# A change to a kernel

A Trainium2 kernel in raw Bass. Each change is traced through the code before it is run; then its result is given, and at the end why.

## The inputs

From the reference program:

~~~python
D_MODEL = 1024
BATCH = 1
SEQ = 256
DEPTH = 2
HEAD_DIM = 64
CHUNK = 64
FOX_HEADS = 4
FOX_BLOCK = 128
GLA_HEADS = 4
GLA_LOWRANK = 16
GLA_TAU = 16.0
RET_HEADS = 4
ROPE_THETA = 10000.0
SSD_HEADS = 8
SSD_GROUPS = 2
SSD_STATE = 64
SSD_CONV = 4
SSD_INNER = SSD_HEADS * HEAD_DIM
SSD_CONV_CH = SSD_INNER + 2 * SSD_GROUPS * SSD_STATE
FOX_W = FOX_HEADS * HEAD_DIM
GLA_W = GLA_HEADS * HEAD_DIM
RET_W = RET_HEADS * HEAD_DIM
N_BRANCH = 4
FFN_HIDDEN = ((8 * D_MODEL + 3 * 256 - 1) // (3 * 256)) * 256
NORM_EPS = 1e-6
IN_SPLITS = (FOX_W, FOX_W, FOX_W, FOX_HEADS,
             GLA_W, GLA_W, GLA_W, GLA_LOWRANK, GLA_W,
             RET_W, RET_W, RET_W, RET_W,
             SSD_INNER, SSD_CONV_CH, SSD_HEADS,
             N_BRANCH * D_MODEL)
N_IN = sum(IN_SPLITS)
N_BRANCHES = 4
BRANCH_WIDTH = D_MODEL // N_BRANCHES
MOBA_HEADS = 4
MOBA_HEAD_DIM = BRANCH_WIDTH // MOBA_HEADS
MOBA_BLOCK = 256
MOBA_TOPK = 3
Q_BLOCK = 128
CONV_WIDTH = 3
DIFF_HEADS = 4
def setup_inputs(seed=0):
    out = dict(first_inputs(seed))
    for name, value in second_inputs(seed + 1).items():
        if name != "x":
            out[name + "_2"] = value
    return out
def setup_inputs(seed=0):
    import zlib
    import numpy as np
    out = dict(_drawn_inputs(seed))
    spreads = {}
    factors = {'fox_qn': 3.825,
     'fox_kn': 5.695,
     'gla_norm': 2.858,
     'ret_norm': 2.851,
     'ssd_conv_b': 3.059,
     'diff_lambda_2': 2.89,
     'ssd_norm': 2.985,
     'diff_subln_g_2': 3.668,
     'pool_scale_2': 2.999,
     'ffn_norm_g_2': 2.861}
    for name, (base, spread) in spreads.items():
        noise = np.random.default_rng([zlib.crc32(name.encode()), seed]).standard_normal(out[name].shape)
        drawn = base * np.exp(spread * noise) if base else spread * noise
        out[name] = jnp.asarray(drawn.astype(out[name].dtype))
    for name, factor in factors.items():
        out[name] = (out[name] * factor).astype(out[name].dtype)
    return out
~~~

## The kernel

This version passes the check below. Parts that the changes do not touch are left out, as marked.

~~~python
import math
from contextlib import ExitStack
import numpy as np
import concourse.bass as bass
from concourse import mybir
F32 = mybir.dt.float32
F32R = mybir.dt.float32r
I32 = mybir.dt.int32
U32 = mybir.dt.uint32
ALU = mybir.AluOpType
ACT = mybir.ActivationFunctionType
AX = mybir.AxisListType.X
P = 128
D = 1024
S = 256
KT = D // P
NT = S // P
# ... lines 18 to 22 left out
NE = 8
MORE = (2 * S) // (P + 1)
JOBS = NE + MORE + 1
FB = 256
RAW = 6
HI = 3
# ... lines 29 to 37 left out
def constants():
    a = np.arange(P)
    j, t = a[:, None], a[None, :]
    parts = [
# ... lines 42 to 49 left out
        ("half", (j // 64 == np.arange(2)[None]) * 1.0),
        ("halfs", (j // 64 == np.arange(2)[None]) * 0.125),
        ("quarter", (j // 32 == np.arange(4)[None]) * 32 ** -0.5),
# ... lines 53 to 58 stand in the diff
    for name, m in parts:
        CST[name] = (at, m.shape[1])
        at += m.shape[1]
    return np.concatenate([m.astype(np.float32) for _, m in parts], 1)
def identity():
    return np.eye(P, dtype=np.float32)
# ... lines 65 to 101 left out
    at, out = 0, []
# ... lines 103 to 123 left out
    J = wa.shape[1] // FB
# ... lines 125 to 166 left out
def program(nc, a, out, stop=99):
    ctx = ExitStack()
    with ctx:
# ... lines 170 to 175 left out
        def sb(name, shape, dtype=F32, at=None):
            size = int(np.prod(shape[1:])) * 4
            if at is None:
                at = top[0]
                top[0] += size + (-size) % 32
                assert top[0] <= base + room, (name, top[0] - base, room)
            return nc.alloc_sbuf_tensor_at(name, shape, dtype, offset=at)
        ring_at = top[0]
        raw = sb("raw", [P, RAW, 2048])
        lo = sb("w_lo", [P, RAW, 2048], F32R, at=ring_at)
        hi = sb("w_hi", [P, HI, 2048], F32R)
# ... lines 187 to 189 left out
        u_at = top[0]
        u = sb("u", [P, NT, 4096])
        g_at = top[0]
        gates = sb("gates", [P, NT, 4096])
        ghi = sb("ghi", [P, 2, NT, P], F32R, at=u_at)
        glo = sb("glo", [P, 2, NT, P], F32R, at=u_at + 2048)
        silu = sb("silu", [P, NT, FB], at=u_at + 4096)
        gprod = sb("gprod", [P, NT, FB], at=u_at + 6144)
        pick = sb("pick", [P, NT, P], at=u_at + 8192)
        pick_g = sb("pick_g", [P, NT, P], at=u_at + 9216)
        pick_t = sb("pick_t", [P, NT, P], at=u_at + 10240)
        y = sb("y", [P, D], at=u_at + 11264)
        hrow = sb("hrow", [P, NT, D], at=g_at)
        rope_t = sb("rope_t", [P, 3, NT, 8, 32], at=g_at + 8192)
        sq = sb("sq", [P, NT, 512], at=g_at + 16384)
        fgain = sb("fgain", [P, D], at=g_at + 16384)
        NC = max(v[0] + v[1] for v in CST.values())
        cst = sb("cst", [P, NC])
        def C(name, lo_=0, n=None):
            at, w = CST[name]
            return cst[:, at + lo_:at + (w if n is None else lo_ + n)]
# ... lines 211 to 232 left out
        E = sb("E", [P, 6, 256])
# ... lines 234 to 273 left out
        i8f = sb("i8f", [P, NT, 2], at=u_at + 15552)
        lgT = sb("lgT", [NE, S], at=u_at + 20480)
        lg8 = sb("lg8", [P, NT, 8], at=u_at + 15616)
        top2 = sb("top2", [P, NT, 4], at=u_at + 15680)
        chosen = sb("chosen", [P, NT, 8], at=u_at + 15744)
        rank = sb("rank", [P, 3, 8], at=u_at + 15808)
        over = sb("over", [P, 4, 8], at=u_at + 15936)
# ... lines 281 to 294 stand in the diff
        free = [sem(f"bank_free{i}") for i in range(8)]
        raw_full = [sem(f"raw_full{i}") for i in range(RAW)]
        hi_ready = sem("hi_ready")
        lo_ready = sem("lo_ready")
        w_used = sem("w_used")
        half_done = sem("half_done")
        x_loaded, cst_loaded, par_loaded = sem("x_loaded"), sem("cst_loaded"), sem("par_loaded")
        narrow_rounded, narrow_split, glab_loaded = sem("narrow_rounded"), sem("narrow_split"), sem("glab_loaded")
        ident_loaded, bias_loaded = sem("ident_loaded"), sem("bias_loaded")
        par2_loaded, rows_out, bias_in, fgain_in, stored = (sem(n) for n in
            ("par2_loaded", "bias_rows_out", "bias_in", "final_gain_in", "stored"))
        narrow_loaded, tiles_set = sem("narrow_loaded"), sem("constant_tiles_set")
        setup_v, setup_s = sem("setup_vector"), sem("setup_scalar")
        norm_rstd, norm_h, norm_hi = sem("norm_rstd"), sem("norm_rows"), sem("norm_hi")
        silu_done, ghi_done = sem("silu_done"), sem("gated_hi")
        route_m, route_e = sem("route_max"), sem("route_exp")
        chosen_ready, routed = sem("chosen_ready"), sem("routed")
        router_rounded, router_split = sem("router_rounded"), sem("router_split")
# ... lines 313 to 318 stand in the diff
                     gla_prod=1, gla_p=4, gate_tanh=2, br_ss=3, br_rstd=3, y_gla=1, y_ret=1, rope=1, ret_decay=4,
# ... lines 320 to 323 left out
        T = {name: sem(name) for name in STEPS}
        def at(name, l, n=1):
            return l * STEPS[name] + n
        uses, fulls = [0] * 8, [0] * 8
        USE, FULL, CH, FFB, HALF = {}, {}, {}, {}, {}
        def claim(key, *banks, streamed=False):
            for b in banks:
                uses[b] += 1
                USE[key, b] = uses[b]
                if not streamed:
                    fulls[b] += 1
                    FULL[key, b] = fulls[b]
# ... lines 336 to 344 left out
        last_x = None
        for k in phases:
# ... lines 347 to 352 left out
            if k[0] in ("mix1", "mix2"):
# ... lines 354 to 370 left out
                last_x = [(b, USE[(k, "out"), b] + 1) for b in range(4)]
            else:
                J = FFJ[k[0]]
                FFB[k] = ffb
                if k[0] == "moe":
                    claim((k, "logits"), X[0])
                    claim((k, "router"), X[0])
                    claim((k, "rank"), X[1])
                    claim((k, "gather"), 2, 3)
# ... lines 380 to 393 stand in the diff
                        for t in range(NT):
                            claim((k, "U", j), 2 * (j % 2) + t, streamed=True)
                            claim((k, "T", j), 2 * (j % 2) + t)
# ... lines 397 to 400 left out
                    last_x = [(b, USE[(k, "D"), b] + 1) for b in X]
        END = c
        def use(key, b):
            return USE[key, b]
        def ev(key, b):
            return USE[key, b] + 1
        def fl(key, b):
            return FULL[key, b]
        def gbank(n, t):
            return 2 * (n % 2) + t
        def walk(eng, J, u0, tr, u1, dn, middle=None, late=lambda: None):
            u0(0, 0, 0)
            u1(0, 0, 1)
            u0(1, 0, 2)
            tr(0, 0)
            u1(1, 0, 3)
            dn(0, 0, 4)
            n = (J - 3) // 2
            def blocks(first, end):
                with eng.Fori(first, end) as it:
                    for j in (1, 2):
                        u0(j + 1, it, 2 + 3 * j)
                        tr(j, it)
                        u1(j + 1, it, 3 + 3 * j)
                        dn(j, it, 4 + 3 * j)
            if middle is None:
                blocks(0, n)
            else:
                blocks(0, n // 2)
                middle()
                blocks(n // 2, n)
            for j in range(1 + 2 * n, J - 1):
                u0(j + 1, 0, 2 + 3 * j)
                tr(j, 0)
                u1(j + 1, 0, 3 + 3 * j)
                dn(j, 0, 4 + 3 * j)
# ... lines 437 to 449 stand in the diff
        def _(sp):
            def fetch(c, src, e=0, per=0):
                if c >= RAW:
                    sp.wait_ge(w_used, c - RAW + 1 + per * e)
                sp.dma_start(raw[:, c % RAW, :], src).then_inc(raw_full[c % RAW], 16)
            for t in range(NT):
                sp.dma_start(x[:, t, :], a["x"][0, t * P:t * P + P, :]).then_inc(x_loaded, 16)
            for c in range(END - 2):
                if c == 2:
# ... lines 459 to 476 stand in the diff
            sp.wait_ge(stored, 16 * NT)
        @block.tensor
        def _(pe):
            mm = nc.tensor.matmul
            ident = ident_t[:, :]
            def tr(dst, src):
                return nc.tensor.transpose(dst, src, ident)
# ... lines 484 to 820 left out
            def feed_forward(k, J):
                c0 = CH[k]
                def up(j, it, c, half):
                    if j == 0:
                        for i in (2 * half, 2 * half + 1):
                            pe.wait_ge(free[X[i]], ev(("norm", k[1], k[0]), X[i]))
                    banks = [gbank(j, t) for t in range(NT)]
                    if half == 0:
                        for b in banks:
                            pe.wait_ge(free[b], use((k, "U", j), b) + 2 * it)
                    gemm_half(banks, c0 + c, 4 * half, half == 0, half == 1, it)
                def turn(j, it):
# ... lines 833 to 837 left out
                def down(j, it, c):
                    if j == 0:
                        for b in X:
                            pe.wait_ge(free[b], use((k, "D"), b))
                    for t in range(NT):
                        b = gbank(j, t)
                        pe.wait_ge(free[b], ev((k, "T", j), b) + 2 * it)
# ... lines 845 to 869 stand in the diff
                        pe.wait_ge(free[b], use((k, "U", j), b) + 2 * it + JU[b] * e)
                    if j == 0:
                        pe.wait_ge(free[2 + half], ev((k, "gather"), 2 + half) + JU[2 + half] * e)
                    s, h = (c0 + c) % RAW, (c0 + c) % HI
                    pe.wait_ge(lo_ready, c0 + c + 1 + 6 * it + per * e)
                    for m in range(4):
                        kt, w = 4 * half + m, slice(m * 512, m * 512 + 512)
                        mm(bank[b][:, :], xhi[:, kt, 0:P], hi[:, h, w], start=kt == 0, stop=False)
# ... lines 878 to 890 stand in the diff
                    tr(bank[b][:, 0:P], gprod[:, 0, 0:P])
                    tr(bank[b][:, P:2 * P], gprod[:, 0, P:2 * P]).then_inc(full[b], 1)
                def down(j, it, c):
# ... lines 894 to 912 stand in the diff
                    norm(k, ready)
# ... lines 914 to 917 left out
                else:
# ... lines 919 to 931 left out
                    last.then_inc(full[b], 1)
                    b = X[1]
                    pe.wait_ge(free[b], use((k, "rank"), b))
                    pe.wait_ge(chosen_ready, 1)
                    mm(bank[b][:, 0:8], C("triu"), chosen[:, 0, :], start=True, stop=True)
                    for o, m in ((8, "triu"), (16, "ones")):
# ... lines 938 to 947 stand in the diff
            def link(ins):
                links[0] += 1
                ins.then_inc(act_link, 1)
                act.wait_ge(act_link, links[0])
            def go(dst, src, f, **kw):
                return nc.scalar.activation(dst, src, f, **kw)
            def conv(c, it=0, eo=0, per=0):
                if c >= END and not per:
                    return
                act.wait_ge(raw_full[c % RAW], 16 * (c // RAW + 1) + 16 * it + 16 * (per // RAW) * eo)
                if c >= HI:
                    act.wait_ge(w_used, c - HI + 1 + 6 * it + per * eo)
                go(hi[:, c % HI, :], raw[:, c % RAW, :], ACT.Copy).then_inc(hi_ready, 1)
# ... lines 961 to 1022 left out
            def wait_full(key, b):
                act.wait_ge(full[b], fl(key, b))
# ... lines 1025 to 1169 left out
            def mixer(k):
                c0, l = CH[k], k[1]
                first = k[0] == "mix1"
# ... lines 1173 to 1187 left out
            def feed_forward(k, J):
                c0 = CH[k]
                def up_done(j, it, c):
# ... lines 1191 to 1194 left out
                def turn(j, it):
                    for t in range(NT):
                        b = gbank(j, t)
                        act.wait_ge(full[b], fl((k, "T", j), b) + it)
                        go(ghi[:, :, t, :], bank[b][:, 0:FB].rearrange("p (a b) -> p a b", a=2), ACT.Copy).then_inc(ghi_done, 1)
                walk(act, J, lambda j, it, c: conv(c0 + c + 2, it), turn, up_done, lambda j, it, c: conv(c0 + c + 2, it))
            def gathered(k, e):
                for i in range(2):
# ... lines 1203 to 1210 stand in the diff
                    go(silu[:, 0, :], bank[j % 2][:, 0:FB], ACT.Silu).then_inc(silu_done, 1)
                def turn(j, it):
# ... lines 1213 to 1223 stand in the diff
                    last = go(rot[:, i], ang[:, i], ACT.Sin)
                for l in range(L1):
                    go(heads8[:, l, 0:8], heads8[:, l, 0:8], ACT.Exp)
                go(lam[:, :, 0:2], lam[:, :, 0:2], ACT.Exp).then_inc(setup_s, 1)
# ... lines 1228 to 1235 left out
            for k, ready in zip(phases, XREADY):
# ... lines 1237 to 1243 left out
                else:
                    def normalised(t):
                        act.wait_ge(rows_gained, t + 1)
                        go(hrow[:, t, :], hrow[:, t, :], ACT.Copy, scale=nstat[:, 4 + t:5 + t]).then_inc(norm_h, 1)
                    normalised(0)
                    act.wait_ge(route_m, 1)
                    for t in range(NT):
                        last = go(top2[:, t, 0:1], m8[:, t, 1:2], ACT.Exp, bias=top2[:, t, 1:2])
                    last.then_inc(route_e, 1)
# ... lines 1253 to 1262 stand in the diff
        @block.vector
        def _(dve):
            links = [0]
            V = nc.vector
            def link(ins):
                links[0] += 1
                ins.then_inc(dve_link, 1)
                dve.wait_ge(dve_link, links[0])
            def conv(c, it=0, eo=0, per=0):
                if c >= END and not per:
                    return
                dve.wait_ge(hi_ready, c + 1 + 6 * it + per * eo)
                V.tensor_tensor(lo[:, c % RAW, :], raw[:, c % RAW, :], hi[:, c % HI, :].bitcast(F32),
                                ALU.subtract).then_inc(lo_ready, 1)
# ... lines 1277 to 1308 left out
            def wait_full(key, b):
                dve.wait_ge(full[b], fl(key, b))
# ... lines 1311 to 1646 left out
            def feed_forward(k, J):
                c0, f0 = CH[k], FFB[k]
                def up_done(j, it, c):
# ... lines 1650 to 1655 left out
                def turn(j, it):
# ... lines 1657 to 1662 left out
                for n in range(2):
                    if n == 0:
                        dve.wait_ge(half_done, HALF[k, "D"])
                    else:
                        dve.wait_ge(w_used, c0 + 3 * J)
                    for t in range(NT):
# ... lines 1669 to 1680 stand in the diff
                    dve.wait_ge(gather_hi, 2 * e + i + 1)
# ... lines 1682 to 1693 stand in the diff
                    V.tensor_tensor(gprod[:, 0, :], bank[j % 2][:, FB:2 * FB], silu[:, 0, :], ALU.mult).then_inc(free[j % 2], 1)
                def turn(j, it):
# ... lines 1696 to 1713 stand in the diff
                wait_full(key, b)
# ... lines 1715 to 1728 left out
                    last = V.tensor_scalar(chosen[:, t, :], C("experts"), i8f[:, t, 0:1], None, ALU.is_equal)
                link(last)
                for t in range(NT):
                    last = V.scalar_tensor_tensor(out=chosen[:, t, :], in0=C("experts"), scalar=i8f[:, t, 1:2], in1=chosen[:, t, :],
                                                  op0=ALU.is_equal, op1=ALU.add)
# ... lines 1734 to 1739 left out
                    V.tensor_scalar(gate8[:, t, :], C("experts"), i8f[:, t, 0:1], top2[:, t, 2:3], ALU.is_equal, ALU.mult)
                    last = V.tensor_scalar(lg8[:, t, :], C("experts"), i8f[:, t, 1:2], top2[:, t, 3:4], ALU.is_equal, ALU.mult)
# ... lines 1742 to 1746 left out
                dve.wait_ge(free[b], ev(key, b))
# ... lines 1748 to 1768 stand in the diff
                link(V.tensor_copy(posf[:, :], posi[:, :]))
# ... lines 1770 to 1810 left out
            for k in phases:
# ... lines 1812 to 1816 left out
                elif k[0] != "moe":
# ... lines 1818 to 1826 stand in the diff
            G = nc.gpsimd
            links = [0]
            def link(ins):
                links[0] += 1
                ins.then_inc(pool_link, 1)
                pool.wait_ge(pool_link, links[0])
# ... lines 1833 to 1883 left out
            def merge(k):
                l, name = k[1], "merged" if k[0] == "mix1" else "merged_b"
                for br in range(1, 3):
                    banks = (0, 1, 2, 3) if br % 2 == 0 else X
                    for t in range(NT):
                        for n in range(2):
                            b0, b = 2 * t + n, banks[2 * t + n]
                            if br == 1:
                                pool.wait_ge(free[b0], ev((k, "up", 0), b0))
                            else:
                                pool.wait_ge(T[name], at(name, l, 4 * (br - 2) + 2 * t + n + 1))
# ... lines 1895 to 1900 stand in the diff
                        pool.wait_ge(free[b], v)
                    pool.dma_start(biasT[:, :, :], bass.AP(scratch.tensor, 0, [[1, P], [384, 8], [1, S]])).then_inc(bias_in, 16)
# ... lines 1903 to 1906 left out
                elif k[0] == "norm" and k[2] == "moe":
                    for b, v in ready:
                        pool.wait_ge(free[b], v)
# ... lines 1910 to 1915 stand in the diff
                    pool.dma_start(glab[:, :], a["gla_b"][k[1]].partition_broadcast(P)).then_inc(glab_loaded, 16)
# ... lines 1917 to 1919 left out
                elif k[0] == "mix2":
                    merge(k)
# ... lines 1922 to 1930 stand in the diff
TWO_PI_2 = float(np.float32(2 * math.pi - 6.28125))
# ... lines 1932 to 1948 left out
    arrays.update(cst=constants(), ident=identity(), onehot=bias_buckets(), poolw=pool_matrices(), ones8=np.ones((1, 8), np.float32))
    arrays.update(par=parameter_block(inputs), narrow=narrow_block(inputs))
    for name in _PACKED:
        del arrays[name]
    arrays.update(wdense=dense_stream(inputs), wexpert=expert_stream(inputs))
# ... lines 1954 to 1961 left out
~~~

## The check

Each version is built for the chip and then run in the instruction-level simulator with its race detector on. The run must end, and the outputs must be finite and agree with the reference within bounds. A version can fail by a data race, a semaphore race, a deadlock, NaN or inf, wrong values, a read of memory that it has not written, or a refusal by the build. The simulator fills memory that was never written with NaN and refuses most reads of bytes that still belong to an earlier tile.

## Change 1, to the kernel above

~~~diff
--- before.py
+++ after.py
@@ -53,6 +53,7 @@
         ("experts", np.zeros((P, 1)) + np.arange(NE)[None]),
         ("countdown", np.zeros((P, 1)) + NE - np.arange(NE)[None]),
         ("slots", np.zeros((P, 1)) + np.arange(P)[None]),
+        ("tokens", np.arange(P)[:, None] + P * np.arange(NT)[None]),
         ("freq", np.zeros((P, 1)) + (np.float32(10000.0) ** (-np.arange(32, dtype=np.float32) / np.float32(32)))[None]),
     ]
     at = 0
@@ -281,14 +282,33 @@
         prod8 = sb("prod8", [P, 2 * NT, 8], at=u_at + 24576)
         jobtab = sb("jobtab", [P, 2 * NT, JOBS], at=u_at + 24576 + 128)
         jobpos, jobgate = jobtab[:, 0:NT], jobtab[:, NT:2 * NT]
+        xg = sb("xg", [P, D], at=u_at + 28672)
+        rows_i = sb("rows_i", [P, NT, 16], I32, at=u_at + 24960)
+        match = sb("match", [P, NT, 2, 8], at=u_at + 25088)
+        place = sb("place", [P, NT, 8], at=u_at + 25216)
+        beyond = sb("beyond", [P, NT, 8], at=u_at + 25280)
+        shift = sb("shift", [P, 8], at=u_at + 25344)
+        limit = sb("limit", [P, 1], at=u_at + 25376)
+        where_f = sb("where_f", [P, NT, 2], at=u_at + 25408)
+        where_i = sb("where_i", [P, NT, 2], I32, at=u_at + 25440)
+        back_f = sb("back_f", [P, NT, 2], at=u_at + 25472)
+        back_i = sb("back_i", [P, NT, 2], I32, at=u_at + 25504)
+        share_w = sb("share_w", [P, NT, 2], at=u_at + 26368)
+        slot_i = sb("slot_i", [P, 1], I32, at=u_at + 25568 - 32)
+        slot_now = sb("slot_now", [P, 1], I32, at=u_at + 25568)
+        zero_i = sb("zero_i", [P, JOBS * 16], I32, at=u_at + 25600)
+        back = [sb("back0", [P, NT, D], at=g_at + 8192), sb("back1", [P, NT, D], at=g_at + 20480)]
         moe_sq = sb("moe_sq", [P, NT, D], at=g_at + 20480)
-        jobs_f = sb("jobs_f", [P, 4], at=u_at + 16384)
-        jobs_i = sb("jobs_i", [P, 4], I32, at=u_at + 16448)
+        jobs_f = sb("jobs_f", [P, 8], at=u_at + 16384)
+        jobs_i = sb("jobs_i", [P, 8], I32, at=u_at + 16448)
         if top[0] > base + room:
             raise ValueError("SBUF")
         bank = [ctx.enter_context(nc.psum_tensor(f"bank{i}", [P, 512], F32)) for i in range(8)]
         X = [4, 5, 6, 7]
         scratch = nc.dram_tensor("bias_rows", (8, 384), F32, kind="Internal").ap()
+        normal_rows = nc.dram_tensor("normal_rows", (S, D), F32, kind="Internal").ap()
+        slot_rows = nc.dram_tensor("slot_rows", (JOBS * P, 16), I32, kind="Internal").ap()
+        expert_rows = nc.dram_tensor("expert_rows", (JOBS * P, D), F32, kind="Internal").ap()
         def sem(name):
             return ctx.enter_context(nc.semaphore(name))
         full = [sem(f"bank_full{i}") for i in range(8)]
@@ -313,6 +333,10 @@
         rows_gained = sem("rows_gained")
         pick_ready = sem("pick_ready")
         gather_hi = sem("gather_hi")
+        normal_out, slots_zeroed, places_ready, slots_filled = (sem(n) for n in
+            ("normal_rows_out", "slots_zeroed", "places_ready", "slots_filled"))
+        slot_in, xg_in, y_out, rows_back, x_summed = (sem(n) for n in
+            ("slot_in", "gathered_rows_in", "expert_rows_out", "expert_rows_back", "x_summed"))
         moe_gain_in = sem("moe_gain_in")
         dve_link, act_link, pool_link = sem("vector_link"), sem("scalar_link"), sem("pool_link")
         STEPS = dict(z_abs=1, z_log=1, decay=1, fox_ss=1, fox_rstd=1, fox_qn=1, builds=12, fox_max=4,
@@ -380,14 +404,13 @@
                     u0, f0 = list(uses), list(fulls)
                     for j in range(J):
                         claim((k, "U", j), j % 2, streamed=True)
-                        if j == 0:
-                            claim((k, "scatter"), X[2], X[3], 2, 3)
-                            claim((k, "turned"), X[2])
                         if j == J - 1:
                             claim((k, "next"), 2, 3)
                         claim((k, "T", j), j % 2)
                     claim((k, "D"), X[0], X[1], streamed=True)
                     JU, JF = [m - n for m, n in zip(uses, u0)], [m - n for m, n in zip(fulls, f0)]
+                    claim((k, "turned"), X[2])
+                    claim((k, "scatter"), X[2], X[3], 2, 3)
                     c += 2
                 else:
                     for j in range(J):
@@ -437,13 +460,40 @@
             late()
             tr(J - 1, 0)
             dn(J - 1, 0, 3 * J - 1)
+        def job_walk(eng, J, first, u0, tr, u1, dn, behind, late):
+            u0(0, 0, 1 if first else 0)
+            if not first:
+                dn(J - 1, 0, 1)
+            u1(0, 0, 2)
+            if not first:
+                behind()
+            u0(1, 0, 3)
+            tr(0, 0)
+            u1(1, 0, 4)
+            dn(0, 0, 5)
+            n = (J - 3) // 2
+            with eng.Fori(0, n) as it:
+                for j in (1, 2):
+                    u0(j + 1, it, 3 + 3 * j)
+                    tr(j, it)
+                    u1(j + 1, it, 4 + 3 * j)
+                    dn(j, it, 5 + 3 * j)
+            for j in range(1 + 2 * n, J - 1):
+                u0(j + 1, 0, 3 + 3 * j)
+                tr(j, 0)
+                u1(j + 1, 0, 4 + 3 * j)
+                if j == J - 2:
+                    late()
+                dn(j, 0, 5 + 3 * j)
+            tr(J - 1, 0)
         def each_job(eng, job):
-            with eng.Fori(0, NE) as e:
-                job(e)
-            nj = eng.value_load(jobs_i[0:1, MORE:MORE + 1], min_val=NE, max_val=NE + MORE)
+            job(0, True)
+            with eng.Fori(1, NE) as e:
+                job(e, False)
+            nj = eng.value_load(jobs_i[0:1, MORE + 1:MORE + 2], min_val=NE, max_val=NE + MORE)
             with eng.If(nj > NE):
                 with eng.Fori(NE, nj) as e:
-                    job(e)
+                    job(e, False)
             return nj
         block = ctx.enter_context(nc.Block())
         @block.sync
@@ -459,18 +509,24 @@
                     sp.dma_start(cst[:, :], a["cst"]).then_inc(cst_loaded, 16)
                 fetch(c, a["wdense"][c])
             c0, per = END - 2, 3 * FFJ["moe"]
-            with sp.Fori(0, NE) as e:
-                for c in range(per):
-                    fetch(c0 + c, a["wexpert"][bass.ds(e, 1), c].rearrange("a p n -> (a p) n"), e, per)
+            def chunk(expert, n):
+                return a["wexpert"][bass.ds(expert, 1), n].rearrange("a p n -> (a p) n")
+            def job(e, expert, before):
+                for o in range(per):
+                    fetch(c0 - 1 + o, chunk(before, per - 1) if o == 1 else chunk(expert, max(o - 1, 0)), e, per)
+            for n in range(per - 1):
+                fetch(c0 + n, a["wexpert"][0, n])
+            with sp.Fori(1, NE) as e:
+                job(e, e, e - 1)
             sp.wait_ge(routed, 1)
-            nj = sp.value_load(jobs_i[0:1, MORE:MORE + 1], min_val=NE, max_val=NE + MORE)
+            nj = sp.value_load(jobs_i[0:1, MORE + 1:MORE + 2], min_val=NE, max_val=NE + MORE)
             with sp.If(nj > NE):
                 with sp.Fori(NE, nj) as e:
-                    expert = sp.value_load(jobs_i[0:1, bass.ds(e - NE, 1)], min_val=0, max_val=NE - 1)
-                    for c in range(per):
-                        fetch(c0 + c, a["wexpert"][bass.ds(expert, 1), c].rearrange("a p n -> (a p) n"), e, per)
-            for c in range(2):
-                fetch(c0 + c, a["wexpert"][0, 0], nj, per)
+                    before, expert = (sp.value_load(jobs_i[0:1, bass.ds(e - NE + i, 1)], min_val=0, max_val=NE - 1) for i in range(2))
+                    job(e, expert, before)
+            before = sp.value_load(jobs_i[0:1, bass.ds(nj - NE, 1)], min_val=0, max_val=NE - 1)
+            fetch(c0 - 1, chunk(before, per - 1), nj, per)
+            fetch(c0, a["wexpert"][0, 0], nj, per)
             for t in range(NT):
                 sp.wait_ge(norm_h, NT * len([k for k in phases if k[0] == "moe"]) + t + 1)
                 sp.dma_start(out[t * P:t * P + P, :], hrow[:, t, :]).then_inc(stored, 16)
@@ -845,25 +901,47 @@
                     gemm_rows(X, c0 + c, lambda kk, t: (ghi[:, kk, t, :], glo[:, kk, t, :]), j == 0, j == J - 1, it,
                               by_half=j == J - 1)
                 walk(pe, J, lambda j, it, c: up(j, it, c, 0), turn, lambda j, it, c: up(j, it, c, 1), down)
-            def gather(k, e):
+            def gather(k):
                 pe.wait_ge(norm_h, NT)
-                pe.wait_ge(pick_ready, e + 1)
+                pe.wait_ge(pick_ready, 1)
                 for i in range(2):
                     b = 2 + i
-                    pe.wait_ge(free[b], use((k, "gather"), b) + JU[b] * e)
+                    pe.wait_ge(free[b], use((k, "gather"), b))
                     for m in range(4):
                         for t in range(NT):
                             last = mm(bank[b][:, m * P:m * P + P], hrow[:, t, (4 * i + m) * P:(4 * i + m + 1) * P],
                                       pick[:, t, :], start=t == 0, stop=t == NT - 1)
                     last.then_inc(full[b], 1)
-            def scatter(k, e):
+            def scatter(k, J, nj):
+                c = CH[k] - 1
+                down_rows(k, J, J - 1, 0, 0, nj)
+                b, last = X[2], nj - 1
+                pe.wait_ge(pick_ready, 2)
+                pe.wait_ge(free[b], use((k, "turned"), b))
+                for t in range(NT):
+                    turned = tr(bank[b][:, t * P:t * P + P], pick_g[:, t, :])
+                turned.then_inc(full[b], 1)
                 for b in (X[0], X[1]):
-                    pe.wait_ge(free[b], use((k, "D"), b) + JU[b] * e)
+                    pe.wait_ge(free[b], ev((k, "D"), b) + JU[b] * last)
                 for b, (t, n) in zip((X[2], X[3], 2, 3), ((0, 0), (0, 1), (1, 0), (1, 1))):
-                    pe.wait_ge(free[b], use((k, "scatter"), b) + JU[b] * e)
+                    pe.wait_ge(free[b], use((k, "scatter"), b) + JU[b] * last)
                     mm(bank[b][:, :], pick_t[:, t, :], y[:, n * 512:n * 512 + 512], start=True, stop=True).then_inc(full[b], 1)
-            def expert_job(k, J, e):
-                c0, per = CH[k], 3 * J
+            def down_rows(k, J, j, it, o, e, job=None):
+                job = e - 1 if job is None else job
+                pe.wait_ge(free[j % 2], ev((k, "T", j), j % 2) + 2 * it + JU[j % 2] * job)
+                c = CH[k] - 1 + o
+                s, h = c % RAW, c % HI
+                pe.wait_ge(lo_ready, c + 1 + 6 * it + 3 * J * e)
+                for m in range(2):
+                    for n in range(2):
+                        dst, first, final = bank[X[n]][:, :], j == 0 and m == 0, j == J - 1 and m == 1
+                        w = slice(m * 1024 + n * 512, m * 1024 + n * 512 + 512)
+                        mm(dst, ghi[:, m, 0, :], hi[:, h, w], start=first, stop=False)
+                        mm(dst, glo[:, m, 0, :], hi[:, h, w], start=False, stop=False)
+                        last = mm(dst, ghi[:, m, 0, :], lo[:, s, w], start=False, stop=final)
+                last.then_inc(w_used, 1)
+            def expert_job(k, J, e, first):
+                c0, per = CH[k] - 1, 3 * J
                 def up(j, it, c, half):
                     b = j % 2
                     if half == 0:
@@ -878,13 +956,14 @@
                         mm(bank[b][:, :], xlo[:, kt, 0:P], hi[:, h, w], start=False, stop=False)
                         last = mm(bank[b][:, :], xhi[:, kt, 0:P], lo[:, s, w], start=False, stop=kt == KT - 1)
                     last.then_inc(w_used, 1)
-                def middle():
-                    scatter(k, e)
-                    b = X[2]
-                    pe.wait_ge(free[b], use((k, "turned"), b) + JU[b] * e)
-                    for t in range(NT):
-                        last = tr(bank[b][:, t * P:t * P + P], pick_g[:, t, :])
-                    last.then_inc(full[b], 1)
+                def next_rows():
+                    pe.wait_ge(xg_in, 16 * e + 16)
+                    for i in range(2):
+                        b = 2 + i
+                        pe.wait_ge(free[b], use((k, "next"), b) + JU[b] * e)
+                        for m in range(4):
+                            last = tr(bank[b][:, m * P:m * P + P], xg[:, (4 * i + m) * P:(4 * i + m + 1) * P])
+                        last.then_inc(full[b], 1)
                 def turn(j, it):
                     b = j % 2
                     pe.wait_ge(free[b], use((k, "T", j), b) + 2 * it + JU[b] * e)
@@ -894,19 +973,9 @@
                     if j == 0:
                         for b in (X[0], X[1]):
                             pe.wait_ge(free[b], use((k, "D"), b) + JU[b] * e)
-                    pe.wait_ge(free[j % 2], ev((k, "T", j), j % 2) + 2 * it + JU[j % 2] * e)
-                    s, h = (c0 + c) % RAW, (c0 + c) % HI
-                    pe.wait_ge(lo_ready, c0 + c + 1 + 6 * it + per * e)
-                    for m in range(2):
-                        for n in range(2):
-                            o, first, final = bank[X[n]][:, :], j == 0 and m == 0, j == J - 1 and m == 1
-                            w = slice(m * 1024 + n * 512, m * 1024 + n * 512 + 512)
-                            mm(o, ghi[:, m, 0, :], hi[:, h, w], start=first, stop=False)
-                            mm(o, glo[:, m, 0, :], hi[:, h, w], start=False, stop=False)
-                            last = mm(o, ghi[:, m, 0, :], lo[:, s, w], start=False, stop=final)
-                    last.then_inc(w_used, 1)
-                walk(pe, J, lambda j, it, c: up(j, it, c, 0), turn, lambda j, it, c: up(j, it, c, 1), down,
-                     middle, lambda: gather(k, e + 1))
+                    down_rows(k, J, j, it, c, e, None if j == J - 1 else e)
+                job_walk(pe, J, first, lambda j, it, c: up(j, it, c, 0), turn, lambda j, it, c: up(j, it, c, 1), down,
+                         lambda: None, next_rows)
             pe.wait_ge(ident_loaded, 16)
             for k, ready in zip(phases, XREADY):
                 if k[0] == "norm":
@@ -938,10 +1007,10 @@
                         mm(bank[b][:, o:o + 8], C("ones"), chosen[:, 0, :], start=True, stop=False)
                         last = mm(bank[b][:, o:o + 8], C(m), chosen[:, 1, :], start=False, stop=True)
                     last.then_inc(full[b], 1)
-                    gather(k, 0)
+                    gather(k)
                     pe.wait_ge(routed, 1)
-                    nj = each_job(pe, lambda e: expert_job(k, FFJ["moe"], e))
-                    scatter(k, nj)
+                    nj = each_job(pe, lambda e, first: expert_job(k, FFJ["moe"], e, first))
+                    scatter(k, FFJ["moe"], nj)
         @block.scalar
         def _(act):
             links = [0]
@@ -1203,8 +1272,12 @@
                     b = 2 + i
                     act.wait_ge(full[b], fl((k, "gather"), b) + JF[b] * e)
                     go(xhi[:, 4 * i:4 * i + 4, 0:P], bank[b][:, :].rearrange("p (m n) -> p m n", m=4), ACT.Copy).then_inc(gather_hi, 1)
-            def expert_job(k, J, e):
-                c0, per = CH[k], 3 * J
+            def rows_done(k, J, o, e):
+                act.wait_ge(w_used, CH[k] - 1 + o + 1 + 3 * J * e)
+                for n in range(2):
+                    go(y[:, n * 512:n * 512 + 512], bank[X[n]][:, :], ACT.Copy).then_inc(free[X[n]], 1)
+            def expert_job(k, J, e, first):
+                c0, per = CH[k] - 1, 3 * J
                 def up_done(j, it, c):
                     conv(c0 + c + 2, it, e, per)
                     act.wait_ge(w_used, c0 + c + 1 + 6 * it + per * e)
@@ -1213,11 +1286,8 @@
                     b = j % 2
                     act.wait_ge(full[b], fl((k, "T", j), b) + it + JF[b] * e)
                     go(ghi[:, :, 0, :], bank[b][:, 0:FB].rearrange("p (a b) -> p a b", a=2), ACT.Copy).then_inc(ghi_done, 1)
-                walk(act, J, lambda j, it, c: conv(c0 + c + 2, it, e, per), turn, up_done,
-                     lambda j, it, c: conv(c0 + c + 2, it, e, per), late=lambda: gathered(k, e + 1))
-                act.wait_ge(w_used, c0 + per + per * e)
-                for n in range(2):
-                    go(y[:, n * 512:n * 512 + 512], bank[X[n]][:, :], ACT.Copy).then_inc(free[X[n]], 1)
+                job_walk(act, J, first, lambda j, it, c: conv(c0 + c + 2, it, e, per), turn, up_done,
+                         lambda j, it, c: conv(c0 + c + 2, it, e, per), lambda: rows_done(k, J, 1, e), lambda: gathered(k, e + 1))
             def setup():
                 act.wait_ge(setup_v, 1)
                 for i in range(2):
@@ -1253,10 +1323,11 @@
                     normalised(1)
                     gathered(k, 0)
                     act.wait_ge(routed, 1)
-                    nj = each_job(act, lambda e: expert_job(k, FFJ["moe"], e))
+                    nj = each_job(act, lambda e, first: expert_job(k, FFJ["moe"], e, first))
+                    rows_done(k, FFJ["moe"], 0, nj)
                     def last_job(t):
                         for b in ((X[2], X[3]), (2, 3))[t]:
-                            act.wait_ge(free[b], ev((k, "scatter"), b) + JU[b] * nj)
+                            act.wait_ge(free[b], ev((k, "scatter"), b) + JU[b] * (nj - 1))
                     norm(("norm", 0, None), n, None, last_job)
             if phases[-1][0] != "moe":
                 norm(("norm", 0, None), n, last_x)
@@ -1669,12 +1740,18 @@
                         b = X[2 * t + n]
                         xx = x[:, t, n * 512:n * 512 + 512]
                         V.tensor_tensor(xx, bank[b][:, :], xx, ALU.add).then_inc(free[b], 1)
-            def pick_tokens(e):
+            def pick_first():
                 for t in range(NT):
-                    where = jobpos[:, t, bass.ds(e, 1)]
-                    V.tensor_scalar(pick[:, t, :], C("slots"), where, None, ALU.is_equal)
-                    last = V.tensor_scalar(pick_g[:, t, :], C("slots"), where, jobgate[:, t, bass.ds(e, 1)], ALU.is_equal, ALU.mult)
+                    last = V.tensor_scalar(pick[:, t, :], C("slots"), jobpos[:, t, 0:1], None, ALU.is_equal)
                 last.then_inc(pick_ready, 1)
+            def pick_last(k, e):
+                b = X[2]
+                for t in range(NT):
+                    last = V.tensor_scalar(pick_g[:, t, :], C("slots"), jobpos[:, t, bass.ds(e, 1)], jobgate[:, t, bass.ds(e, 1)],
+                                           ALU.is_equal, ALU.mult)
+                last.then_inc(pick_ready, 1)
+                wait_full((k, "turned"), b)
+                V.tensor_copy(pick_t[:, :, :].rearrange("p t n -> p (t n)"), bank[b][:, 0:NT * P]).then_inc(free[b], 1)
             def gathered(k, e):
                 for i in range(2):
                     b, rows = 2 + i, slice(4 * i, 4 * i + 4)
@@ -1682,12 +1759,13 @@
                     V.tensor_tensor(xlo[:, rows, 0:P], bank[b][:, :].rearrange("p (m n) -> p m n", m=4),
                                     xhi[:, rows, 0:P].bitcast(F32), ALU.subtract).then_inc(free[b], 1)
             def scattered(k, e):
+                dve.wait_ge(x_summed, NT)
                 for b, (t, n) in zip((X[2], X[3], 2, 3), ((0, 0), (0, 1), (1, 0), (1, 1))):
                     xx = x[:, t, n * 512:n * 512 + 512]
                     dve.wait_ge(full[b], fl((k, "scatter"), b) + JF[b] * e)
                     V.tensor_tensor(xx, bank[b][:, :], xx, ALU.add).then_inc(free[b], 1)
-            def expert_job(k, J, e):
-                c0, per, f0 = CH[k], 3 * J, FFB[k]
+            def expert_job(k, J, e, first):
+                c0, per, f0 = CH[k] - 1, 3 * J, FFB[k]
                 def up_done(j, it, c):
                     conv(c0 + c + 2, it, e, per)
                     dve.wait_ge(silu_done, f0 + j + 1 + 2 * it + J * e)
@@ -1696,18 +1774,11 @@
                     dve.wait_ge(ghi_done, f0 + j + 1 + 2 * it + J * e)
                     V.tensor_tensor(glo[:, :, 0, :], bank[j % 2][:, 0:FB].rearrange("p (a b) -> p a b", a=2),
                                     ghi[:, :, 0, :].bitcast(F32), ALU.subtract).then_inc(free[j % 2], 1)
-                def middle():
-                    scattered(k, e)
-                    b = X[2]
-                    dve.wait_ge(full[b], fl((k, "turned"), b) + JF[b] * e)
-                    V.tensor_copy(pick_t[:, :, :].rearrange("p t n -> p (t n)"), bank[b][:, 0:NT * P]).then_inc(free[b], 1)
-                    pick_tokens(e + 1)
-                walk(dve, J, lambda j, it, c: conv(c0 + c + 2, it, e, per), turn, up_done,
-                     lambda j, it, c: conv(c0 + c + 2, it, e, per), middle, lambda: gathered(k, e + 1))
+                job_walk(dve, J, first, lambda j, it, c: conv(c0 + c + 2, it, e, per), turn, up_done,
+                         lambda j, it, c: conv(c0 + c + 2, it, e, per), lambda: None, lambda: gathered(k, e + 1))
             def route(k):
                 b, key = X[0], (k, "router")
-                V.memset(pick_t[:, :, :], 0.0)
-                V.memset(y[:, :], 0.0)
+                V.tensor_copy(rows_i[:, :, :], C("tokens").unsqueeze(2).to_broadcast([P, NT, 16]))
                 V.memset(jobtab[:, :, :], -1.0)
                 wait_full((k, "logits"), b)
                 V.tensor_copy(lgT[:, :], bank[b][0:NE, 0:S]).then_inc(free[b], 1)
@@ -1748,21 +1819,48 @@
                 link(V.scalar_tensor_tensor(out=rank[:, 0:NT, :], in0=chosen[:, :, :], scalar=1e6, in1=rank[:, 0:NT, :],
                                             op0=ALU.mult, op1=ALU.add))
                 link(V.tensor_scalar(jobpos[:, :, 0:NE], rank[:, 0:NT, :], 1000001.0, None, ALU.subtract))
-                pick_tokens(0)
+                pick_first()
                 link(V.tensor_scalar(over[:, 0, :], rank[:, 2, :], float(P), None, ALU.is_gt))
-                V.tensor_reduce(jobs_f[:, MORE:MORE + 1], over[:, 0, :], AX, ALU.add)
+                V.tensor_reduce(jobs_f[:, MORE + 1:MORE + 2], over[:, 0, :], AX, ALU.add)
                 link(V.tensor_tensor(over[:, 1, :], over[:, 0, :], C("countdown"), ALU.mult))
                 link(V.max(over[:, 2, :], over[:, 1, :]))
+                link(V.tensor_scalar(shift[:, :], C("countdown"), over[:, 2, 0:1], -1.0, ALU.is_lt, ALU.add))
+                for i in range(1, MORE):
+                    link(V.scalar_tensor_tensor(out=shift[:, :], in0=C("countdown"), scalar=over[:, 2, i:i + 1], in1=shift[:, :],
+                                                op0=ALU.is_lt, op1=ALU.add))
+                link(V.tensor_tensor(shift[:, :], shift[:, :], C("countdown"), ALU.add))
+                link(V.tensor_scalar(shift[:, :], shift[:, :], float(P), None, ALU.mult))
+                V.scalar_tensor_tensor(out=beyond[:, :, :], in0=jobpos[:, :, 0:NE], scalar=P - 0.5,
+                                       in1=shift[:, :].unsqueeze(1).to_broadcast([P, NT, NE]), op0=ALU.is_gt, op1=ALU.mult)
+                for t in range(NT):
+                    last = V.scalar_tensor_tensor(out=place[:, t, :], in0=C("experts"), scalar=float(P), in1=jobpos[:, t, 0:NE],
+                                                  op0=ALU.mult, op1=ALU.add)
+                    for i in range(2):
+                        last = V.tensor_scalar(match[:, t, i, :], C("experts"), i8f[:, t, i:i + 1], None, ALU.is_equal)
+                link(last)
+                link(V.tensor_tensor(place[:, :, :], place[:, :, :], beyond[:, :, :], ALU.add))
+                link(V.tensor_tensor(match[:, :, :, :], match[:, :, :, :], place[:, :, :].unsqueeze(2).to_broadcast([P, NT, 2, NE]),
+                                     ALU.mult))
+                link(V.tensor_reduce(where_f[:, :, :], match[:, :, :, :], AX, ALU.add))
+                V.tensor_copy(where_i[:, :, :], where_f[:, :, :]).then_inc(places_ready, 1)
+                gathered(k, 0)
+                link(V.tensor_scalar_add(jobs_f[:, MORE + 1:MORE + 2], jobs_f[:, MORE + 1:MORE + 2], float(NE)))
+                link(V.tensor_scalar(limit[:, :], jobs_f[:, MORE + 1:MORE + 2], float(P), -float(P), ALU.mult, ALU.add))
+                V.scalar_tensor_tensor(out=share_w[:, :, :], in0=where_f[:, :, :], scalar=limit[:, 0:1], in1=top2[:, :, 2:4],
+                                       op0=ALU.is_lt, op1=ALU.mult)
+                link(V.scalar_tensor_tensor(out=back_f[:, :, :], in0=where_f[:, :, :], scalar=limit[:, 0:1], in1=where_f[:, :, :],
+                                            op0=ALU.is_lt, op1=ALU.mult))
+                V.tensor_copy(back_i[:, :, :], back_f[:, :, :])
                 for i in range(MORE):
                     link(V.tensor_scalar(over[:, 3, :], over[:, 1, :], over[:, 2, i:i + 1], None, ALU.is_equal))
                     link(V.tensor_tensor(prod8[:, :, :], jobtab[:, :, 0:NE], over[:, 3, :].unsqueeze(1).to_broadcast([P, 2 * NT, NE]),
                                          ALU.mult))
                     link(V.tensor_reduce(jobtab[:, :, NE + i:NE + i + 1], prod8[:, :, :], AX, ALU.add))
                 V.tensor_scalar(jobpos[:, :, NE:NE + MORE], jobpos[:, :, NE:NE + MORE], float(P), None, ALU.subtract)
-                link(V.tensor_scalar(jobs_f[:, 0:MORE], over[:, 2, 0:MORE], -1.0, float(NE), ALU.mult, ALU.add))
-                link(V.tensor_scalar(jobs_f[:, 0:MORE], jobs_f[:, 0:MORE], float(NE - 1), None, ALU.min))
-                link(V.tensor_scalar_add(jobs_f[:, MORE:MORE + 1], jobs_f[:, MORE:MORE + 1], float(NE)))
-                V.tensor_copy(jobs_i[:, :], jobs_f[:, :]).then_inc(routed, 1)
+                V.memset(jobs_f[:, 0:1], float(NE - 1))
+                link(V.tensor_scalar(jobs_f[:, 1:MORE + 1], over[:, 2, 0:MORE], -1.0, float(NE), ALU.mult, ALU.add))
+                link(V.tensor_scalar(jobs_f[:, 1:MORE + 1], jobs_f[:, 1:MORE + 1], float(NE - 1), None, ALU.min))
+                V.tensor_copy(jobs_i[:, 0:MORE + 2], jobs_f[:, 0:MORE + 2]).then_inc(routed, 1)
                 dve.wait_ge(routed, 1)
             def setup():
                 dve.wait_ge(cst_loaded, 16)
@@ -1818,9 +1916,9 @@
                     feed_forward(k, FFJ[k[0]])
                 else:
                     route(k)
-                    gathered(k, 0)
-                    nj = each_job(dve, lambda e: expert_job(k, FFJ["moe"], e))
-                    scattered(k, nj)
+                    nj = each_job(dve, lambda e, first: expert_job(k, FFJ["moe"], e, first))
+                    pick_last(k, nj - 1)
+                    scattered(k, nj - 1)
             norm(("norm", 0, None), n)
         @block.gpsimd
         def _(pool):
@@ -1895,6 +1993,46 @@
                             pool.wait_ge(free[b], ev((k, "up", br), b))
                             m = u[:, t, n * 512:n * 512 + 512]
                             G.tensor_tensor(m, m, gates[:, t, br * 1024 + n * 512:br * 1024 + n * 512 + 512], ALU.add).then_inc(T[name], 1)
+            def expert_jobs(k):
+                pool.dma_start(fgain[:, :], a["final_norm_g_2"].partition_broadcast(P)).then_inc(fgain_in, 16)
+                pool.wait_ge(norm_h, NT)
+                pool.dma_start(normal_rows.rearrange("(t p) d -> p t d", p=P), hrow[:, :, :]).then_inc(normal_out, 16)
+                pool.wait_ge(slots_zeroed, 16)
+                pool.wait_ge(places_ready, 1)
+                for t in range(NT):
+                    for i in range(2):
+                        pool.indirect_dma_start(slot_rows, bass.IndirectOffsetOnAxis(where_i[:, t, i:i + 1], 0),
+                                                rows_i[:, t, :], None).then_inc(slots_filled, 16)
+                pool.wait_ge(slots_filled, 16 * 2 * NT)
+                pool.wait_ge(normal_out, 16)
+                def fetch_rows(e):
+                    pool.dma_start(slot_i[:, :], slot_rows[bass.ds(e * P, P), 0:1]).then_inc(slot_in, 16)
+                    pool.wait_ge(slot_in, 16 * e)
+                    link(G.tensor_copy(slot_now[:, :], slot_i[:, :]))
+                    pool.indirect_dma_start(xg[:, :], None, normal_rows, bass.IndirectOffsetOnAxis(slot_now[:, 0:1], 0)).then_inc(xg_in, 16)
+                def job(e, first):
+                    if not first:
+                        for n in range(2):
+                            pool.wait_ge(free[X[n]], ev((k, "D"), X[n]) + JU[X[n]] * (e - 1))
+                        pool.dma_start(expert_rows[bass.ds((e - 1) * P, P), :], y[:, :]).then_inc(y_out, 16)
+                        pool.wait_ge(y_out, 16 * e)
+                        for b in (2, 3):
+                            pool.wait_ge(full[b], fl((k, "next"), b) + JF[b] * (e - 1))
+                    fetch_rows(e + 1)
+                pool.wait_ge(routed, 1)
+                each_job(pool, job)
+                for t in range(NT):
+                    for i in range(2):
+                        pool.indirect_dma_start(back[i][:, t, :], None, expert_rows,
+                                                bass.IndirectOffsetOnAxis(back_i[:, t, i:i + 1], 0)).then_inc(rows_back, 16)
+                pool.wait_ge(rows_back, 16 * 2 * NT)
+                for t in range(NT):
+                    for i in range(2):
+                        last = G.tensor_scalar(back[i][:, t, :], back[i][:, t, :], share_w[:, t, i:i + 1], None, ALU.mult)
+                link(last)
+                for t in range(NT):
+                    link(G.tensor_tensor(back[0][:, t, :], back[0][:, t, :], back[1][:, t, :], ALU.add))
+                    G.tensor_tensor(x[:, t, :], x[:, t, :], back[0][:, t, :], ALU.add).then_inc(x_summed, 1)
             for k, ready in zip(phases, XREADY):
                 if k[0] == "norm" and k[2] == "mix2" and k[1] == 0:
                     for b, v in ready:
@@ -1910,6 +2048,10 @@
                     pool.wait_ge(moe_gain_in, 16)
                     for t in range(NT):
                         G.tensor_tensor(hrow[:, t, :], x[:, t, :], mgain[:, :], ALU.mult).then_inc(rows_gained, 1)
+                    link(G.memset(zero_i[:, :], 0))
+                    pool.dma_start(slot_rows.rearrange("(p j) n -> p (j n)", p=P), zero_i[:, :]).then_inc(slots_zeroed, 16)
+                elif k[0] == "moe":
+                    expert_jobs(k)
                 elif k[0] == "norm" and k[2] == "mix1" and k[1] > 0:
                     for b, v in ready:
                         pool.wait_ge(free[b], v)
@@ -1922,9 +2064,6 @@
                     if k[1] == L1 - 1 and ("moe", k[1]) in phases:
                         pool.wait_ge(full[X[2]], fl((k, "dy1"), X[2]))
                         pool.dma_start(mgain[:, :], a["ffn_norm_g_2"][k[1]].partition_broadcast(P)).then_inc(moe_gain_in, 16)
-            for b, v in last_x:
-                pool.wait_ge(free[b], v)
-            pool.dma_start(fgain[:, :], a["final_norm_g_2"].partition_broadcast(P)).then_inc(fgain_in, 16)
 FFJ = {"ffn1": FH1 // FB, "ffn2": FH1 // FB, "moe": FH2 // FB}
 LAM_INIT = [0.8 - 0.6 * math.exp(-0.3 * i) for i in range(L1)]
 LOG_GAMMA = [float(np.log(np.float32(1.0) - np.float32(2.0) ** np.float32(-5.0 - h))) for h in range(RH)]
~~~

### Trace

1. Hunks in order.
 - `constants`: adds the table "tokens", [P, 2].
 - Tiles: `xg`, `rows_i`, `match`, `place`, `where_*`, `back_*`, `share_w`, `slot_*` and `zero_i` inside `u`; `back0` and `back1` inside `gates`; `jobs_f` and `jobs_i` become 8 wide. Three DRAM tensors are added.
 - Semaphores: nine new ones.
 - Claims: "scatter" and "turned" move behind `JU`/`JF`; "next" stays in the job.
 - `job_walk`/`each_job`: the last down block of job e-1 runs inside job e, and job 0 is peeled.
 - SP: the chunk order is shifted to match.
 - PE, ACT, DVE: the gather of later jobs becomes a transpose of `xg`, with one scatter at the end.
 - Pool: scatters token numbers, fetches rows, stores `y`, and sums rows back into `x`. The load of `fgain` moves earlier.

2. Space. `MORE` = 512//129 = 3 and `JOBS` = 12. `jobtab` ends at 24704+192 = 24896. Then `rows_i` 24960–25088, `match` to 25216, `place` to 25280, `beyond` to 25344, `shift` to 25376, `limit` at 25376, `where_f` 25408, `where_i` 25440, `back_f` 25472, `back_i` 25504, `slot_i` 25536, `slot_now` 25568, `zero_i` 25600–26368, `share_w` 26368, `xg` 28672–32768, the end of `u`. None overlap. `back0` is g_at+8192–16384, `fgain` 16384–20480, `back1` 20480–28672. `back1` shares bytes with `moe_sq`. Pool writes it only after `norm_h`, and the final norm follows `scattered`, which waits `x_summed`. The address of `mgain` is left out.

3. Chunk order. With c0 = CH-1, job 0 uses o = 1..3J-1, chunks CH..CH+3J-2. SP loads `for n in range(per - 1)` there. Job 1 starts at CH-1+3J, contiguous. SP's o=0 is chunk 0 (`u0(0)`), o=1 is the old expert's chunk 3J-1 (`dn(J-1)`), o=2 is chunk 1, and o=3J-1 is chunk 3J-2, which is `dn(J-2)` at 5+3(J-2). After the jobs, `fetch(c0 - 1, chunk(before, per - 1), nj, per)` feeds `down_rows(k, J, J - 1, 0, 0, nj)`. The lookahead `conv(c0 + c + 2)` at o=3J-1 reaches o=1 of job nj, for which SP supplies the dummy `fetch(c0, ...)`. Every count meets a load.

4. Could the delayed down block lose `ghi` or `glo`? ACT overwrites `ghi` in `turn(0)` of job e, after a `full` raised by the PE transpose `tr(0,0)`, issued after `dn(J-1)`. The Trainium skill's TensorE page states that matmuls start and complete in program order. `down_rows` waits `ev((k, "T", j), ...) + JU * (e-1)`, so `glo` is complete. Both directions are held.

5. Bank counts. Let USE of "gather" on bank 2 be g, so "next" is g+1 and JU[2] = 1. `next_rows` of job e waits g+1+e: job 0 needs the gather freed, job 7 needs seven more. Scatter's use is g+2+(nj-1), exactly gather plus nj nexts. X[2] has JU 0, so "turned" without a term is right. On full, `gathered(k, e+1)` waits fl(gather)+e+1, equal to fl(next)+e. D on X[0] and X[1] is freed by `rows_done` in `behind`, before `dn(0)` at o=5 needs it.

6. Is `y` overwritten while its DMA reads it? ACT writes the rows of job e-1 during job e. Pool's store of job e-2 sits in its job e-1, which runs `pool.wait_ge(y_out, 16 * e)` (value 16(e-1)) before `fetch_rows(e)`. That fetch raises `xg_in`, for which PE waits `16 * e + 16` in its own job e-1, and ACT's `gathered(k, e)` waits that bank. The write in job e therefore comes after the store. For job 1 there is no earlier store.

7. Are `xg` or `slot_now` reused early? Before `fetch_rows(e+1)`, Pool waits `full` of "next" for e-1 on banks 2 and 3. PE had waited xg_in 16e, so the former gather is complete and its transposes have read it. `slot_i` is protected by `link(G.tensor_copy(...))`. The last fetch is nj ≤ 11, rows 1408–1536 of 1536.

8. Does a cycle arise? Pool job e needs D of e-1 freed (ACT `behind`); PE's `late` needs Pool; nothing in `behind` needs `late` of the same job. DVE's `gathered(k, 0)` now precedes `routed`. It needs `gather_hi`, from ACT before its `routed` wait, from PE's `gather(k)` before its own, from `pick_ready` 1 already set. No cycle appears.

9. Slot numbers. A chosen token has `jobpos` = rank-1. Overflow in expert e, i-th overflow job, should be 128(8+i)+jobpos-128, a shift of 128(8-e-1+i). `shift` is (countdown - 1 + number of larger overflow countdowns)·128, the same. For e=2 alone: 640, and 256+128+640 = 1024 = 8·128. Unchosen entries are finite and are zeroed by `match`. Slots are unique, so the scatters name different rows.

10. Empty slots stay zero and fetch token row 0, finite. `limit` is (nj-1)·128; rows beyond it have `back_i` = 0 and `share_w` = 0, and row 0 was stored in job 1. The last job's gate comes from `pick_last(k, nj - 1)`. `expert_rows` is never read unwritten. `jobs_i` = [7, three overflow experts, nj], and SP reads `before` and `expert` at e-8 and e-7. These agree.

11. `xhi` and `xlo`: `late` follows `u1(J-1)`, so the `full` of the transposes implies that all up blocks have read them. `silu` and `gprod`: `u1(0)` of the next job follows `tr(J-1)` on PE, so both have been read.

12. Pool hazards. `zero_i` is linked before its DMA, `slots_zeroed` and `places_ready` precede the scatters, and `slots_filled` is awaited at 64 in full. `normal_out` is awaited before any gather. Pool touches only SBUF and DRAM. The early `fgain` load covers `sq`; Pool had waited the moe norm's ready banks, but the squares code is left out. `x` is summed before `scattered` adds to it.

13. Operands. The broadcast of `place` has three free dimensions, which is the pattern size the Trainium skill gives for tensor_tensor. The 4-byte-run slot read is slow yet expressible.

14. No fault was found. The riskiest access is ACT's rewrite of `y` against Pool's store, closed by `pool.wait_ge(y_out, 16 * e)` ahead of `fetch_rows(e + 1)`. What remains open is unprinted overlays (`mgain`, `sq`) and how unordered indirect scatters into one DRAM tensor are judged. The forecast is that the version should pass.

Verdict before the run: it passes the check (chance of passing: 73 in 100).

### Result

The version failed with a data race.

~~~text
RaceCondition: Single-core race (core 0)
READ(slot_now_140) without proper synchronization with prior op WRITE(slot_now_140) which is Pool instruction #173, but this READ is only synchronized with Pool instructions through #169.
Prior Instruction I-14487 :  PL TensorCopy wait:S[slot_in]>=R[Pool_tmp_14484] out=[dt.int32@slot_now_140_set:[[1, 128], [1, 1]]] in=[dt.int32@slot_i_139_set:[[1, 128], [1, 1]]]  update:S[pool_link]++1
Current Instruction I-14491 :  PL DMACopy out=[dt.float32@xg_127_set:[[1024, 128], [1, 1024]]] in=[dt.float32@normal_rows_set:[[1024, 256], [1, 1024]], dt.int32@slot_now_140_set:[[1, 128], [1, 1]], R[Pool_last_index_14489]] queue=qPoolDynamic mode=Copy oob_is_err=True cce_op=AluOpType.bypass single_packet=False ant_dge_precooked=False  update:S[gathered_rows_in]+=16
~~~

## Trying a fix

The message says that the indirect gather reads `slot_now` while ordered only after Pool instruction #169; the copy that wrote it is #173. Between them, `link` should order the two. But `link` bakes a Python count into `pool.wait_ge(pool_link, links[0])`, and `fetch_rows` is called inside the `Fori` bodies of `each_job`. A body is traced once, so in its second pass the same count is already met by the first pass's copy: four Pool instructions per job, 169 + 4 = 173. The change's `link(G.tensor_copy(slot_now[:, :], slot_i[:, :]))` set this off. Step 7 trusted that line. The repair needs a wait that grows with `e`, or an explicit drain between the copy and the gather; a semaphore of its own gives such a wait. It also keeps loop increments out of `pool_link`, whose baked counts the closing sums' `link` calls would otherwise find already passed.

~~~diff
--- before.py
+++ after.py
@@ -339,4 +339,5 @@
             ("slot_in", "gathered_rows_in", "expert_rows_out", "expert_rows_back", "x_summed"))
         moe_gain_in = sem("moe_gain_in")
+        slot_copied = sem("slot_copied")
         dve_link, act_link, pool_link = sem("vector_link"), sem("scalar_link"), sem("pool_link")
         STEPS = dict(z_abs=1, z_log=1, decay=1, fox_ss=1, fox_rstd=1, fox_qn=1, builds=12, fox_max=4,
@@ -2009,5 +2010,6 @@
                     pool.dma_start(slot_i[:, :], slot_rows[bass.ds(e * P, P), 0:1]).then_inc(slot_in, 16)
                     pool.wait_ge(slot_in, 16 * e)
-                    link(G.tensor_copy(slot_now[:, :], slot_i[:, :]))
+                    G.tensor_copy(slot_now[:, :], slot_i[:, :]).then_inc(slot_copied, 1)
+                    pool.wait_ge(slot_copied, e)
                     pool.indirect_dma_start(xg[:, :], None, normal_rows, bass.IndirectOffsetOnAxis(slot_now[:, 0:1], 0)).then_inc(xg_in, 16)
                 def job(e, first):
~~~

`fetch_rows` gets 1, 2, and so on up to `nj`, one copy per call, so the wait for `e` counts exactly this call's copy. With no `link` left in a loop, the sums after the jobs wait for true counts. The cost is one more semaphore, whose total is not printed. The run stopped early in the jobs, so the row sums and the last scatter are still untested. A pass is likely. Chance of passing: 80 in 100.

The patched version passed the check.

The run confirms that a per-job count on `slot_copied` orders the copy before the gather; the patched version was not run on a chip. The patch cures the fault: the wait stands where the old one was meant to stand and gives up no part of the change.

## Why change 1 failed

The deciding rule is that a constant wait orders a repeated instruction only until its semaphore first reaches that constant; in a runtime loop, a wait for work of the same trip has to follow the trip where its semaphore only counts up. The rule comes from the code of `link` and the message. Before the change, Pool ran no job loop in the printed lines; for a linked instruction that runs once, with no link in a runtime loop before it, the baked constant is right.

The Trainium skill's GPSIMD page says that consecutive Pool instructions are no barrier between Q7 cores. A pair of them generates the descriptors; whether offsets copied by other cores could be stale on a chip was not run.

The trace in hindsight. Step 7 is wrong: "`slot_i` is protected by `link(G.tensor_copy(...))`". It took the helper for a wait on every trip, without running it for e=1 and e=2. Neighbouring waits in the job loop carry `e`; this one does not.

Step 12 checked the link on `zero_i`, which is before the loop and exact, but no step visited the links after the loop. Three traced links meet 1 + 7 + (nj - 8) runs: 8 runs when nj is 8, an excess of 5, and 11 runs when nj is 11, an excess of 8. So `link(last)` and the link on `back[0]` plus `back[1]` pass early too, leaving those sums unordered for a checker (not run in that state).

Step 14 ranked `y` as riskiest; the counts there hold.

To carry over. When a helper that waits on a trace-time counter is called inside a runtime loop, compare its constant with the semaphore's value on the second trip and after the loop; where the semaphore only counts up, a wait in the body for work of the same trip must move with the trip, while a wait for something that happens once may stay constant.
